# A change to a kernel

A Trainium2 kernel in Tile. Each change is traced through the code before it is run; then its result is given, and at the end why.

## The inputs

From the reference program:

~~~python
D_MODEL = 1024
BATCH = 1
SEQ = 2048
DEPTH = 1
CHUNK = 64
POOL_WIDTH = D_MODEL // 2
POOL_GROUPS = 4
POOL_GROUP_DIM = POOL_WIDTH // POOL_GROUPS
POOL_WINDOWS = (2, 4, 8, 16)
CONV_WIDTH = D_MODEL // 2
CONV_K = 31
D_FF = 4 * D_MODEL
IN_COLS = POOL_WIDTH + 2 * CONV_WIDTH + 2 * D_MODEL
EPS = 1e-6
kernel_name = "hybrid_pool_conformer_conv_gated_block"
_drawn_inputs = setup_inputs
def setup_inputs(seed: int = 0) -> dict:
    key = jax.random.key(seed)
    ks = jax.random.split(key, 20)
    L, D = DEPTH, D_MODEL
    nrm = lambda k, shape, fan_in: jax.random.normal(k, shape, jnp.float32) * (fan_in ** -0.5)
    gain = lambda k, shape: 1.0 + 0.05 * jax.random.normal(k, shape, jnp.float32)
    return {
        "x": jax.random.normal(ks[0], (BATCH, SEQ, D), jnp.float32),
        "norm_mix_pre": gain(ks[1], (L, D)),
        "w_in": nrm(ks[2], (L, D, IN_COLS), D),
        "pool_w": nrm(ks[3], (L, POOL_GROUPS, POOL_GROUP_DIM, POOL_GROUP_DIM), POOL_GROUP_DIM),
        "pool_scale": gain(ks[4], (L, POOL_WIDTH)),
        "w_pool_out": nrm(ks[5], (L, POOL_WIDTH, D), POOL_WIDTH),
        "conv_w": nrm(ks[6], (L, CONV_K, CONV_WIDTH), CONV_K),
        "conv_b": 0.02 * jax.random.normal(ks[7], (L, CONV_WIDTH), jnp.float32),
        "conv_ln_g": gain(ks[8], (L, CONV_WIDTH)),
        "conv_ln_b": 0.02 * jax.random.normal(ks[9], (L, CONV_WIDTH), jnp.float32),
        "w_conv_out": nrm(ks[10], (L, CONV_WIDTH, D), CONV_WIDTH),
        "w_o": nrm(ks[11], (L, D, D), D),
        "norm_mix_post": gain(ks[12], (L, D)),
        "norm_mlp_pre": gain(ks[13], (L, D)),
        "w_up": nrm(ks[14], (L, D, D_FF), D),
        "w_down": nrm(ks[15], (L, D_FF, D), D_FF),
        "norm_mlp_post": gain(ks[16], (L, D)),
    }
def setup_inputs(seed=0):
    import zlib
    import numpy as np
    out = dict(_drawn_inputs(seed))
    spreads = {}
    factors = {'conv_b': 3.583, 'conv_ln_b': 6.818}
    for name, (base, spread) in spreads.items():
        noise = np.random.default_rng([zlib.crc32(name.encode()), seed]).standard_normal(out[name].shape)
        drawn = base * np.exp(spread * noise) if base else spread * noise
        out[name] = __import__('jax').numpy.asarray(drawn.astype(out[name].dtype))
    for name, factor in factors.items():
        out[name] = (out[name] * factor).astype(out[name].dtype)
    return out
~~~

## The kernel

This version passes the check below. Parts that the changes do not touch are left out, as marked.

~~~python
from contextlib import ExitStack, contextmanager
import concourse.bass as bass
import concourse.tile as tile
from concourse import mybir
from concourse._compat import with_exitstack
from concourse.masks import make_identity
F32 = mybir.dt.float32
F32R = mybir.dt.float32r
I32 = mybir.dt.int32
AF = mybir.ActivationFunctionType
ALU = mybir.AluOpType
NOSYNC = mybir.DependencyInfo(mybir.DependencyClass.NoSync, mybir.DependencyReason.SCHED_ONLY)
P = 128
D = 1024
SEQ = 2048
T = 512
TB = 1024
NB = SEQ // TB
DC = D // P
CPS = DC // 2
CW = 512
CC = CW // P
TAPS = 31
DFF = 4096
SLABS = DFF // D
WINDOWS = (2, 4, 8, 16)
HALO = 16
EPS = 1e-6
AHEAD = 260
URGENT = 1500
SQ = 2.0**-24
MAGIC = float(0x5F3759DF)
C_PRE = 0
# ... lines 34 to 39 left out
C_MPOST = 40
# ... lines 41 to 46 left out
def f32(ap):
    return ap.bitcast(F32)
# ... lines 49 to 62 left out
):
    nc = tc.nc
    def pool(name, bufs, stack=ctx, **kw):
        return stack.enter_context(tc.tile_pool(name=name, bufs=bufs, **kw))
# ... lines 67 to 70 left out
    p_wr = pool("pwr", 5)
    p_ws = pool("pws", 2)
    p_wh = pool("pwh", 3)
    p_wl = pool("pwl", 3)
# ... lines 75 to 77 left out
    def nm(s):
        seq[0] += 1
        return f"{s}_{seq[0]}"
    def mk(pl, tag, dt=F32, shape=(P, TB)):
        return pl.tile(list(shape), dt, tag=tag, name=nm(tag))
    def dram(tag, shape=(P, TB), dt=F32):
        return p_dram.tile(list(shape), dt, tag=nm(tag), name=nm(tag))
    def two(ap):
        return ap.rearrange("p (c t) -> p c t", c=2)
    def per_token(ap):
        return ap.unsqueeze(1).to_broadcast([P, 2, T])
    def add(o, a, b):
        return nc.vector.tensor_tensor(o, a, b, op=ALU.add)
    def sub(o, a, b):
        return nc.vector.tensor_tensor(o, a, b, op=ALU.subtract)
    def mul(o, a, b):
        return nc.vector.tensor_tensor(o, a, b, op=ALU.mult)
    def load(o, src):
        return nc.sync.dma_start(o, src)
    marks = {}
    def mark(i):
        marks[i.ins.engine] = i.ins
        return i
    @contextmanager
    def behind():
        traced = nc.cur_bb.bb.instructions
        last, at = traced[-1], dict(marks)
        yield
        start = next(k for k in reversed(range(len(traced))) if traced[k] is last) + 1
        for i in traced[start:]:
            to = at.get(i.engine, at.get(mybir.EngineType.PE))
# ... lines 109 to 115 stand in the diff
    nc.gpsimd.memset(f32(ones), 1.0)
    inv_d = p_const.tile([P, 1], F32, tag="invd", name="inv_d")
    nc.gpsimd.memset(inv_d, 1.0 / D)
    inv_c = p_const.tile([P, 1], F32, tag="invc", name="inv_c")
    nc.gpsimd.memset(inv_c, 1.0 / CW)
    mean_c = p_const.tile([P, P], F32R, tag="meanc", name="mean_c")
# ... lines 122 to 124 left out
    vd = [dram("vd", (P, TAPS - 1 + SEQ)) for _ in range(CC)]
    ud = [dram("ud", (P, HALO + SEQ)) for _ in range(CC)]
    def clear_halos():
        for c in range(CC):
            load(vd[c][:, : TAPS - 1], zero)
            load(ud[c][:, :HALO], zero[:, :HALO])
    sad, sbd, mad, x1d = (
        {(b, c, t): dram(tag) for b in range(NB) for c in range(CPS) for t in (0, 1)}
        for tag in ("sad", "sbd", "mad", "x1d")
    )
    yd, zd, mxd = (
        {(b, c, p): dram(tag, dt=dt) for b in range(NB) for c in range(CC) for p in parts}
# ... lines 137 to 139 left out
    def col(i):
        return cst[:, i : i + 1]
    def split(src, pl, tag):
        hi = mk(pl, tag, F32R)
        lo = mk(pl, tag, F32R)
        nc.scalar.copy(hi, src)
        sub(lo, src, f32(hi))
        return hi, lo
    def split_w(src, n=TB, key=None, b=0):
        hi = mk(p_wh, "wh", F32R)
        lo = mk(p_wl, "wl", F32R)
        nc.scalar.copy(hi[:, :n], src[:, :n])
        if key is not None and b:
            load(f32(lo), lod[key])
            return hi, lo
        sub(lo[:, :n], src[:, :n], f32(hi[:, :n]))
        if key is not None:
# ... lines 157 to 164 stand in the diff
    def passes(n):
        order = [(0, k, p) for k in range(n - 1) for p in (0, 1)]
        order += [(1, k, 0) for k in range(n - 1)]
        return order + [(0, n - 1, 0), (0, n - 1, 1), (1, n - 1, 0)]
    def matmuls(ps, w, at, rhs, start=True, stop=True):
        order = passes(len(rhs))
        for n, (wp, k, xp) in enumerate(order):
            i = nc.tensor.matmul(
                ps,
                w[wp][:, (at + k) * P : (at + k + 1) * P],
                rhs[k][xp],
                start=start and n == 0,
                stop=stop and n == len(order) - 1,
                skip_group_check=True,
            )
        return i
    def psum(lab):
        return ps_mm.tile([P, TB], F32, tag="mm", name=nm(lab))
    def cell_rhs(cells):
        return [
            tuple(part[:, c * T : (c + 1) * T] for part in cell) for cell in cells for c in (0, 1)
        ]
    def product(ps, w, cells, start=True, stop=True):
        rhs = cell_rhs(cells)
        for q in (0, 1):
            mark(matmuls(ps[:, q * T : (q + 1) * T], w, 4 * q, rhs, start, stop))
    def weight_parts(src, key, b):
        raw, s = {}, {}
        def get(q):
            if q not in raw:
                raw[q] = mk(p_wr, "wr")
                load(raw[q], src[q])
            return raw[q]
        def minus(a, b, op=sub):
            o = mk(p_ws, "ws")
            op(o, a, b)
            return o
        def source(i):
            if i == 7:
                return minus(get(0), get(2))
            if i == 6:
                s[1] = minus(get(2), get(3), add)
                s[2] = minus(s[1], get(0))
                return s[2]
            if i == 5:
                return s[1]
            if i == 3:
# ... lines 212 to 218 stand in the diff
        def minus(a, b):
            o = mk(*tmp)
            sub(o, a, b)
            return o
        J = (0, 1)
        B = [(0, 0), (1, 0)], [(0, 1), (1, 1)], [(2, 0), (3, 0)], [(2, 1), (3, 1)]
        for i, cells in ((7, None), (1, B[0]), (2, B[2])):
            ops[i] = []
            for j in J:
                x = minus(raw(2 + j, 1), raw(j, 1)) if cells is None else raw(*cells[j])
                ops[i].append(split(x, pl, tag))
                yield
        t1, t2 = [], []
        ops[6] = []
        for j in J:
            t1.append(minus(raw(j, 1), raw(j, 0)))
            t2.append(minus(raw(2 + j, 1), t1[j]))
            ops[6].append(split(t2[j], pl, tag))
            yield
        ops[4] = []
        for j in J:
            ops[4].append(split(minus(raw(2 + j, 0), t2[j]), pl, tag))
            yield
        for i, cells in ((3, [raw(*c) for c in B[3]]), (5, t1)):
            ops[i] = []
            for j in J:
                ops[i].append(split(cells[j], pl, tag))
                yield
    def octet(src, key, b, ops, sink, tmp, lab, bg):
        def held(ps):
# ... lines 249 to 251 left out
        part = weight_parts(src[key], (lab, key), b)
        y = psum(lab)
        product(y, part(7), ops[7], stop=False)
# ... lines 255 to 257 left out
        product(x, part(1), ops[1], stop=False)
# ... lines 259 to 264 left out
        product(x, part(6), ops[6], start=False, stop=False)
        s2 = held(x)
        bg()
        product(y, part(4), ops[4], start=False)
        sink(1, 0, y, s2)
        bg()
        product(x, part(5), ops[5], start=False, stop=False)
        sink(1, 1, x, s7)
        bg()
        product(x, part(3), ops[3], start=False)
# ... lines 275 to 278 left out
    def root_pe(ss, inv_n):
        st = mk(ps_rb, "rb", F32, (P, T))[:, : T // P]
        for g in range(T // P):
            nc.tensor.matmul(
                st[:, g : g + 1], ss[:, g * P : (g + 1) * P], inv_n, start=True, stop=True
            )
        return st
    def root_dve(st, q=None):
# ... lines 287 to 292 left out
        else:
            t = sm("s1")
            mul(t, st, q)
            t2 = sm("s2")
# ... lines 297 to 303 left out
        for _ in range(3):
            t = sm("s1")
            mul(t, y, y)
            t2 = sm("s2")
            nc.vector.scalar_tensor_tensor(t2, t, -0.5, a, op0=ALU.mult, op1=ALU.mult)
            y2 = sm("sy")
            nc.vector.scalar_tensor_tensor(y2, t2, 1.5, y, op0=ALU.add, op1=ALU.mult)
            y = y2
        if q is not None:
            y2 = sm("sy")
            mul(y2, y, q)
            y = y2
        return y
    def spread_dve(y, tmp):
        G = T // P
        yh, yl = small("sp", G, F32R), small("sq", G, F32R)
        nc.vector.tensor_copy(yh, y)
        sub(yl, y, f32(yh))
        dg = mk(*tmp, F32R)
        for i, part in enumerate((yh, yl)):
            nc.vector.tensor_tensor(
                dg[:, i * T : (i + 1) * T].rearrange("p (g q) -> p g q", g=G),
                ident.unsqueeze(1).to_broadcast([P, G, P]),
                f32(part).unsqueeze(2).to_broadcast([P, G, P]),
                op=ALU.mult,
            )
        return dg
    def spread_pe(dg, w=None):
        rb = mk(ps_rb, "rb", F32, (P, T))
        for i in (0, 1):
            nc.tensor.matmul(
                rb, ones if w is None else w, dg[:, i * T : (i + 1) * T],
                start=(i == 0), stop=(i == 1),
            )
        return rb
    def inv_rms(ss, inv_n, tmp, q=None):
# ... lines 340 to 350 stand in the diff
        def __init__(self, tmp):
            self.tmp, self.ss = tmp, None
        def add(self, src, scale=1.0):
            sq = mk(*self.tmp)
            nc.scalar.activation(sq, src, AF.Square, scale=scale)
            if self.ss is None:
                self.ss = sq
            else:
                add(self.ss, self.ss, sq)
        def total(self):
            o = self.ss[:, :T]
            add(o, o, self.ss[:, T:])
            return o
# ... lines 364 to 372 stand in the diff
        return mk(*TR, dt)
    def window(n=TB):
        return mk(p_v, "v", F32, (P, n))
    ORDER_X = ((2, 1), (0, 1), (3, 1), (1, 1), (0, 0), (1, 0), (2, 0), (3, 0))
    def gained(dst, src, gain, c):
        for i in (0, 1):
            s = slice(i * T, (i + 1) * T)
            nc.scalar.activation(dst[:, s], src[:, s], AF.Copy, scale=col(gain + 2 * c + i))
    def lazily(make):
        kept = {}
        def get(c, t):
            if (c, t) not in kept:
                kept[c, t] = make(c, t)
            return kept[c, t]
        return get
    def load_x(b):
        x = {}
        for c, t in ORDER_X:
            x[c, t] = mk(*BIG)
# ... lines 392 to 410 stand in the diff
    def in_stats(b):
        r = mk(p_ss, "r")
        for t in (1, 0):
            sq = Squares(TR)
# ... lines 415 to 426 stand in the diff
        r_in[b] = r
    def input_parts(b, ops):
        x = load_x(b)
        r = r_in[b]
        def make(c, t):
            gained(x[c, t], x[c, t], C_PRE, c)
            mul(two(x[c, t]), two(x[c, t]), per_token(r[:, t * T : (t + 1) * T]))
            return x[c, t]
        yield from token_parts(ops, lazily(make), *BIG, TR)
    def block_out(a, b):
        if b is None:
            return a
        o = tr()
        mark(add(o, a, b))
        return o
    def glu(b, ops, bg):
        for u in (0, 1):
            sg = {}
            def sink(m, t, ps, s):
                g = block_out(ps, s)
                if m == 0:
                    sg[t] = g if s is not None else tr()
                    mark(nc.scalar.activation(sg[t], g, AF.Sigmoid))
                else:
                    sg[t, 1] = g
                if t in sg and (t, 1) in sg:
                    o = sg[t]
                    mul(o, o, sg[t, 1])
                    for i in (0, 1):
                        at = TAPS - 1 + b * TB + t * T
                        load(vd[2 * u + i][:, at : at + T], o[:, i * T : (i + 1) * T])
            octet(w_in, u, b, ops, sink, TR, "glu", bg)
    def pool_in(b, ops, bg):
        def sink(m, t, ps, s):
            o = block_out(ps, s)
            if o is ps:
                o = tr()
                mark(nc.scalar.copy(o, ps))
            for i in (0, 1):
                at = HALO + b * TB + t * T
                load(ud[2 * m + i][:, at : at + T], o[:, i * T : (i + 1) * T])
        octet(w_in, 2, b, ops, sink, TR, "pool", bg)
    def gate(b, ops, at, to, lab, bg):
        for u in (0, 1):
            def sink(m, t, ps, s):
                g = block_out(ps, s)
                o = tr() if g is ps else g
                mark(nc.scalar.activation(o, g, AF.Sigmoid))
                load(to[b, u + 2 * m, t], o)
            octet(w_in, at + u, b, ops, sink, TR, lab, bg)
    def conv_steps(b):
        sm = mk(p_ss, "sm")
        v = None
        for c in range(CC):
# ... lines 481 to 488 stand in the diff
                wk = col(C_CW + c * TAPS + k)
                if k == 0:
                    nc.vector.tensor_scalar(
                        acc, v[:, :TB], wk, col(C_CB + c), op0=ALU.mult, op1=ALU.add
                    )
                else:
                    nc.vector.scalar_tensor_tensor(
                        acc, v[:, k : k + TB], wk, acc, op0=ALU.mult, op1=ALU.add
                    )
                if k == 15 and c + 1 < CC:
                    nv = window(TAPS - 1 + TB)
                    load(nv, vd[c + 1][:, b * TB : b * TB + TAPS - 1 + TB])
                yield
            v = nv
            if c == 0:
                nc.vector.tensor_copy(sm, acc)
            else:
                add(sm, sm, acc)
# ... lines 507 to 514 stand in the diff
            y[c] = window()
            load(y[c], yd[b, c, 0])
        for t in (0, 1):
            s = slice(t * T, (t + 1) * T)
            rb = mk(ps_rb, "rb", F32, (P, T))
            nc.tensor.matmul(rb, mean_c, sh[:, s], start=True, stop=False)
# ... lines 521 to 540 stand in the diff
            yield from inv_rms_steps(
# ... lines 542 to 559 stand in the diff
                load(zd[b, c, i], f32(part))
# ... lines 561 to 579 stand in the diff
            if b == 0:
                mul(
                    s[:, HALO : HALO + w],
# ... lines 583 to 600 stand in the diff
                matmuls(ps[:, s], pw[0], g, [tuple(p[:, s] for p in hl)])
            hi, lo = tr(F32R), tr(F32R)
            nc.scalar.activation(hi, ps, AF.Copy, scale=col(C_PSC + g))
            nc.vector.scalar_tensor_tensor(
                lo, ps, col(C_PSC + g), f32(hi), op0=ALU.mult, op1=ALU.subtract
            )
            yield
            load(mxd[b, g, 0], f32(hi))
            load(mxd[b, g, 1], f32(lo))
            yield
    def fetch(d, b):
        cells = []
        for c in range(CC):
            hl = mk(*BIG, F32R), mk(*BIG, F32R)
            for p in (0, 1):
                load(f32(hl[p]), d[b, c, p])
            cells.append(hl)
# ... lines 618 to 652 stand in the diff
        o, x, rbs = {}, {}, {}
        for ts in halves:
            sq = {t: Squares(TR) for t in ts}
            for c in range(CPS):
                ws = [load_w(w_o[2 * c + i]) for i in (0, 1)]
# ... lines 658 to 667 stand in the diff
                    bg()
            for t in ts:
                for c in (2, 0, 3, 1) if t else (0, 1, 2, 3):
                    x[c, t] = mk(*BIG)
                    load(x[c, t], xt[b, c, t])
                rbs[t] = inv_rms(sq[t].total(), inv_d, TR)
        def make(c, t):
            mul(two(o[c, t]), two(o[c, t]), per_token(rbs[t]))
            add(x[c, t], x[c, t], o[c, t])
            load(x1d[b, c, t], x[c, t])
            gained(o[c, t], x[c, t], C_MPRE, c)
            return o[c, t]
        return lazily(make)
    def mlp_scale(b, buf):
        for t in (0, 1):
            sq = Squares(TR)
            x = {}
            for c in range(CPS + 1):
                if c < CPS:
                    x[c] = buf()
# ... lines 688 to 698 stand in the diff
            q2[b, t] = q
            yield
    def mlp_up(b, ops, bg):
        for u in range(2 * SLABS):
            f = {}
            def sink(m, t, ps, s):
                o = tr()
                if s is not None:
                    mark(add(o, ps, s))
                    ps = o
                mark(nc.scalar.activation(o, ps, AF.Relu))
                nc.scalar.activation(o, o, AF.Square)
                f[m, t] = o
# ... lines 712 to 739 stand in the diff
            next(gen, None)
        return bg
    def drain(gen):
        for _ in gen:
            pass
    ALL = 10000
# ... lines 746 to 755 stand in the diff
    ops = {}
# ... lines 757 to 788 stand in the diff
        def get(o, q):
# ... lines 790 to 840 stand in the diff
            if s == 0:
                acc[i, o, b] = mk(*BIG)
                mark(nc.scalar.copy(acc[i, o, b], ps))
            else:
                a = acc[i, o, b]
# ... lines 846 to 913 stand in the diff
    from concourse.bass_utils import run_bass_kernel_spmd
    g = {k: np.asarray(a)[0] for k, a in inputs.items()}
    def tiles(w):
        k, m = w.shape
        return w.reshape(k // P, P, m // P, P).transpose(2, 1, 0, 3)
    def pairs(w):
        return tiles(w).reshape(4, 2, P, 4, P).transpose(0, 2, 1, 3, 4)
    def cols(w):
        return w.reshape(-1, P).T
# ... lines 923 to 929 left out
    counts = np.stack(
        [w / np.minimum(np.arange(1, HALO + 1, dtype=np.float32), w) for w in WINDOWS]
    ).astype(np.float32)
    params = np.concatenate(
# ... lines 934 to 961 left out
    args = [nc.dram_tensor(k, a.shape, F32, kind="ExternalInput").ap() for k, a in arrays.items()]
    args.append(nc.dram_tensor("out", (NB, CPS, 2, P, TB), F32, kind="ExternalOutput").ap())
# ... lines 964 to 968 left out
~~~

## The check

Each version is built for the chip and then run in the instruction-level simulator with its race detector on. The run must end, and the outputs must be finite and agree with the reference within bounds. A version can fail by a data race, a semaphore race, a deadlock, NaN or inf, wrong values, a read of memory that it has not written, or a refusal by the build. The simulator fills memory that was never written with NaN and refuses most reads of bytes that still belong to an earlier tile. Tile gives a tile its slot at its first write; tiles of one tag take their slots in the order in which the code first writes them, while other ready work may be reordered; a deadlock over slots is found when the kernel is built. The race detector takes semaphore waits and drains, with what follows from them, as order. Queue order serves between TensorE's matmuls and transposes, except in the row-tile case below; on another engine it does not order a compute instruction's write after an earlier compute instruction's read, whatever the distance. It also counts as data races, when nothing orders them, two engines on one PSUM bank and 32-partition quadrant, reads included; two matmuls from different row tiles of one tiling mode into one bank and quadrant; and two Pool instructions in which different Q7 cores both read or both write the same 16 partitions, the cores being counted from each operand's start partition. A wait on an engine's compute instruction covers its earlier compute instructions. Most reads of SBUF or PSUM bytes last written under another tensor's name are refused, padding included.

## Change 1, to the kernel above

~~~diff
--- before.py
+++ after.py
@@ -109,7 +109,6 @@
             if to is not None:
                 tc.add_manual_dep(i, to.name, NOSYNC, reason="background")
     cst = p_const.tile([P, NCONST], F32, tag="cst", name="cst")
-    load(cst, params)
     ident = p_const.tile([P, P], F32, tag="ident", name="ident")
     make_identity(nc, ident)
     ones = p_const.tile([P, P], F32R, tag="ones", name="ones")
@@ -157,8 +156,9 @@
             lod[key] = dram("lod")
             load(lod[key], f32(lo))
         return hi, lo
+    ahead = [AHEAD]
     def load_w(src, n=TB):
-        with tc.high_priority(offset=AHEAD):
+        with tc.high_priority(offset=ahead[0]):
             raw = mk(p_wr, "wr")
             load(raw[:, :n], src)
             return split_w(raw, n)
@@ -212,7 +212,7 @@
                 return minus(get(1), s[2])
             return get({1: 0, 2: 1, 4: 3}[i])
         def part(i):
-            with tc.high_priority(offset=AHEAD):
+            with tc.high_priority(offset=ahead[0]):
                 return split_w(source(i), key=(key, i), b=b)
         return part
     def token_parts(ops, raw, pl, tag, tmp):
@@ -340,11 +340,11 @@
         with tc.high_priority(offset=URGENT):
             return spread_pe(spread_dve(root_dve(root_pe(ss, inv_n), q), tmp))
     def inv_rms_steps(ss, inv_n, tmp, got):
+        yield 1
         st = root_pe(ss, inv_n)
-        yield
+        yield 1
         dg = spread_dve(root_dve(st), tmp)
-        yield
-        yield
+        yield 1
         got(spread_pe(dg))
         yield
     class Squares:
@@ -364,9 +364,9 @@
     p_big = pool("pbig", 28)
     p_tr = pool("ptr", 8)
     early = ExitStack()
-    p_v = pool("pv", 2, early)
     p_y = pool("py", 1, early)
     p_ss = pool("pss", 1, early)
+    p_v = pool("pv", 2, early)
     BIG, TR = (p_big, "big"), (p_tr, "tr")
     W = HALO + TB
     def tr(dt=F32):
@@ -392,19 +392,20 @@
             load(x[c, t], xt[b, c, t])
         return x
     def first_parts(ops):
-        with tc.high_priority(offset=2 * URGENT):
+        r = {}
+        with tc.high_priority(offset=URGENT):
             x = load_x(0)
-        r = {}
-        for t in (1, 0):
-            sq = Squares(TR)
-            for c in (2, 0, 3, 1):
-                sq.add(x[c, t])
-            rb = inv_rms(sq.total(), inv_d, TR)
-            for c in (2, 0, 3, 1):
-                gained(x[c, t], x[c, t], C_PRE, c)
-            r[t] = rb
+            load(cst, params)
+            for t in (1, 0):
+                sq = Squares(TR)
+                for c in (2, 0, 3, 1):
+                    sq.add(x[c, t])
+                r[t] = inv_rms(sq.total(), inv_d, TR)
+                for c in (2, 0, 3, 1):
+                    gained(x[c, t], x[c, t], C_PRE, c)
         def make(c, t):
-            mul(two(x[c, t]), two(x[c, t]), per_token(r[t]))
+            with tc.high_priority(offset=URGENT):
+                mul(two(x[c, t]), two(x[c, t]), per_token(r[t]))
             return x[c, t]
         yield from token_parts(ops, lazily(make), *BIG, TR)
     r_in = {}
@@ -415,12 +416,9 @@
             for c in range(CPS):
                 x = tr()
                 load(x, xt[b, c, t])
-                yield
-                yield
+                yield 1
                 sq.add(x)
             ss = sq.total()
-            yield
-            yield
             yield from inv_rms_steps(
                 ss, inv_d, TR, lambda rb: nc.scalar.copy(r[:, t * T : (t + 1) * T], rb)
             )
@@ -481,8 +479,7 @@
             if v is None:
                 v = window(TAPS - 1 + TB)
                 load(v, vd[c][:, b * TB : b * TB + TAPS - 1 + TB])
-                yield
-                yield
+                yield 1
             nv = None
             acc = mk(p_y, "y")
             for k in range(TAPS):
@@ -507,8 +504,7 @@
             load(yd[b, c, 0], acc)
             yield
         sh, sl = split(sm, *TR)
-        yield
-        yield
+        yield 1
         mu = mk(p_y, "y")
         y = {}
         def prefetch(c):
@@ -521,20 +517,18 @@
             nc.tensor.matmul(rb, mean_c, sl[:, s], start=False, stop=True)
             nc.scalar.copy(mu[:, s], rb)
             prefetch(t)
-            yield
-        yield
+        yield 1
         ss = mk(p_ss, "sm")
         for c in range(CC):
             sub(y[c], y[c], mu)
             load(yd[b, c, 0], y[c])
             sq = ss if c == 0 else tr()
             nc.scalar.activation(sq, y[c], AF.Square)
-            yield
+            if c + 2 < CC:
+                prefetch(c + 2)
+            yield 1
             if c:
                 add(ss, ss, sq)
-            if c + 2 < CC:
-                prefetch(c + 2)
-            yield
         r = mk(p_ss, "r")
         for t in (0, 1):
             s = slice(t * T, (t + 1) * T)
@@ -542,18 +536,16 @@
                 ss[:, s], inv_c, TR, lambda rb: nc.scalar.copy(r[:, s], rb)
             )
             prefetch(t)
-        yield
-        yield
+        yield 1
         for c in range(CC):
             mul(y[c], y[c], r)
             sg, ln = tr(), tr()
             nc.scalar.activation(sg, y[c], AF.Sigmoid, scale=col(C_LG + c), bias=col(C_LB + c))
             nc.scalar.activation(ln, y[c], AF.Identity, scale=col(C_LG + c), bias=col(C_LB + c))
-            yield
-            mul(ln, ln, sg)
             if c + 2 < CC:
                 prefetch(c + 2)
-            yield
+            yield 1
+            mul(ln, ln, sg)
             hl = split(ln, *TR)
             yield
             for i, part in enumerate(hl):
@@ -561,19 +553,16 @@
             yield
     def pool_steps(b):
         pw = []
-        u = {}
-        def prefetch(g):
-            u[g] = mk(p_tr, "tr", F32, (P, W))
-            load(u[g], ud[g][:, b * TB : b * TB + W])
-        prefetch(0)
-        yield
-        yield
         for g in range(CC):
             w = WINDOWS[g]
-            s, m = u[g], 1
+            s, m = window(W), 1
+            load(s, ud[g][:, b * TB : b * TB + W])
+            u = tr()
+            load(u, ud[g][:, HALO + b * TB : HALO + b * TB + TB])
+            yield 1
             while m < w:
                 lo = HALO - (w - 2 * m)
-                s2 = mk(p_tr, "tr", F32, (P, W))
+                s2 = window(W)
                 add(s2[:, lo:], s[:, lo:], s[:, lo - m : W - m])
                 s, m = s2, 2 * m
                 yield
@@ -583,18 +572,14 @@
                     s[:, HALO : HALO + w],
                     cst[:, C_CNT + g * HALO : C_CNT + g * HALO + w],
                 )
-            t = tr()
             nc.vector.scalar_tensor_tensor(
-                t, s[:, HALO:], 1.0 / w, u[g][:, HALO:], op0=ALU.mult, op1=ALU.subtract
+                u, s[:, HALO:], 1.0 / w, u, op0=ALU.mult, op1=ALU.subtract
             )
-            if g + 1 < CC:
-                prefetch(g + 1)
             yield
-            hl = split(t, *TR)
+            hl = split(u, *TR)
             if not pw:
                 pw.append(load_w(w_pool, CW))
-            yield
-            yield
+            yield 1
             ps = psum("mix")
             for t in (0, 1):
                 s = slice(t * T, (t + 1) * T)
@@ -618,35 +603,48 @@
         return cells
     def half(cells, t):
         return [tuple(p[:, t * T : (t + 1) * T] for p in hl) for hl in cells]
+    def ahead_by_one(keys, fetch_one):
+        nxt = fetch_one(keys[0])
+        for i, k in enumerate(keys):
+            cur = nxt
+            if i + 1 < len(keys):
+                nxt = fetch_one(keys[i + 1])
+            yield k, cur
     def branch_a(b, mixed, bg):
-        for c in range(CPS):
-            w = load_w(w_po[c])
-            for t in (0, 1):
-                sg = tr()
-                load(sg, sad[b, c, t])
-                ps = psum("A")
-                for q in (0, 1):
-                    mark(matmuls(ps[:, q * T : (q + 1) * T], w, CC * q, half(mixed, t)))
-                with tc.high_priority(offset=URGENT):
-                    mark(mul(sg, ps, sg))
-                load(mad[b, c, t], sg)
-                bg()
+        def gate_of(k):
+            sg = tr()
+            load(sg, sad[(b, *k)])
+            return sg
+        keys = [(c, t) for c in range(CPS) for t in (0, 1)]
+        for (c, t), sg in ahead_by_one(keys, gate_of):
+            if t == 0:
+                w = load_w(w_po[c])
+            ps = psum("A")
+            for q in (0, 1):
+                mark(matmuls(ps[:, q * T : (q + 1) * T], w, CC * q, half(mixed, t)))
+            with tc.high_priority(offset=URGENT):
+                mark(mul(sg, ps, sg))
+            load(mad[b, c, t], sg)
+            bg()
     def merge(b, bg):
         z = fetch(zd, b)
         merged = {}
-        for c in range(CPS):
-            w = load_w(w_co[c])
-            for t in (1, 0):
-                sg, ma = tr(), tr()
-                load(sg, sbd[b, c, t])
-                load(ma, mad[b, c, t])
-                ps = psum("B")
-                for q in (0, 1):
-                    matmuls(ps[:, q * T : (q + 1) * T], w, CC * q, half(z, t))
-                mark(mul(sg, ps, sg))
-                add(sg, sg, ma)
-                merged[c, t] = split(sg, *BIG)
-                bg()
+        def gate_of(k):
+            sg, ma = tr(), tr()
+            load(sg, sbd[(b, *k)])
+            load(ma, mad[(b, *k)])
+            return sg, ma
+        keys = [(c, t) for c in range(CPS) for t in (1, 0)]
+        for (c, t), (sg, ma) in ahead_by_one(keys, gate_of):
+            if t == 1:
+                w = load_w(w_co[c])
+            ps = psum("B")
+            for q in (0, 1):
+                mark(matmuls(ps[:, q * T : (q + 1) * T], w, CC * q, half(z, t)))
+            mark(mul(sg, ps, sg))
+            add(sg, sg, ma)
+            merged[c, t] = split(sg, *BIG)
+            bg()
         return merged
     q2 = {}
     def out_proj(b, merged, halves, bg):
@@ -658,10 +656,11 @@
                 for t in ts:
                     ps = psum("wo")
                     for i in (0, 1):
-                        matmuls(
+                        i_mm = matmuls(
                             ps[:, i * T : (i + 1) * T], ws[i], 0,
                             cell_rhs([merged[k, t] for k in range(CPS)]),
                         )
+                    mark(i_mm)
                     o[c, t] = mk(*BIG)
                     sq[t].add(ps)
                     gained(o[c, t], ps, C_POST, c)
@@ -688,11 +687,11 @@
                     load(x[c], x1d[b, c, t])
                 if c:
                     sq.add(x[c - 1])
-                yield
+                yield 1
             ss = sq.total()
-            yield
+            yield 1
             st = root_pe(ss, inv_d)
-            yield
+            yield 1
             r = root_dve(st)
             q = p_const.tile([P, T // P], F32, tag=f"q{b}{t}", name=f"q{b}{t}")
             mul(q, r, r)
@@ -712,28 +711,37 @@
                 def keep(i, cell):
                     fd[b, u, i] = dram("fd")
                     load(fd[b, u, i], cell)
-                keep((m, t), o)
+                if (m, t) != (0, 1) or not b:
+                    keep((m, t), o)
                 if len(f) == 4:
                     d = tr()
                     sub(d, f[1, 1], f[0, 1])
-                    keep(3, d)
+                    keep("t3", d)
+                    if b:
+                        sub(o, o, f[0, 0])
+                        keep("t1", o)
                     e = tr()
                     add(e, d, f[0, 0])
-                    keep(2, e)
+                    keep("t2", e)
+                    if b:
+                        h = tr()
+                        sub(h, f[1, 0], e)
+                        keep("t4", h)
             octet(w_up, u, b, ops, sink, TR, "up", bg)
     def none():
         pass
     def driver(n, *gens):
         gens = list(gens)
         def bg(k=n):
+            left = k
             with behind():
-                for _ in range(k):
-                    while gens:
-                        try:
-                            next(gens[0])
+                while left and gens:
+                    left -= 1
+                    try:
+                        if next(gens[0]) and k < ALL:
                             break
-                        except StopIteration:
-                            gens.pop(0)
+                    except StopIteration:
+                        gens.pop(0)
         return bg
     def steps(gen):
         def bg():
@@ -746,10 +754,12 @@
     ops = {}
     drain(first_parts(ops))
     clear_halos()
+    ahead[0] = 45
     glu(0, ops, none)
-    conv = conv_steps(0)
-    pool_in(0, ops, driver(2, conv))
-    bg = driver(3, pool_steps(0), in_stats(1), conv)
+    ahead[0] = AHEAD
+    stats, conv = in_stats(1), conv_steps(0)
+    pool_in(0, ops, driver(2, stats))
+    bg = driver(3, pool_steps(0), stats, conv)
     gate(0, ops, 3, sad, "ga", bg)
     gate(0, ops, 5, sbd, "gb", bg)
     mixed = fetch(mxd, 0)
@@ -757,32 +767,75 @@
     parts = input_parts(1, ops)
     branch_a(0, mixed, steps(parts))
     drain(parts)
-    pool_in(1, ops, driver(3, conv))
-    bg = driver(3, pool_steps(1), conv)
+    pooled, conv1 = pool_steps(1), conv_steps(1)
+    bg = driver(4, conv, pooled)
+    glu(1, ops, bg)
+    pool_in(1, ops, bg)
     gate(1, ops, 3, sad, "ga", bg)
     gate(1, ops, 5, sbd, "gb", bg)
-    glu(1, ops, bg)
-    bg(ALL)
-    merged = merge(0, none)
-    raw = out_proj(0, merged, ((1, 0),), none)
+    with behind():
+        drain(conv)
+    bg = driver(2, pooled, conv1)
+    merged = merge(0, bg)
+    raw = out_proj(0, merged, ((1, 0),), driver(6, pooled, conv1))
+    with behind():
+        drain(pooled)
     mixed = fetch(mxd, 1)
     ops = {}
     parts = token_parts(ops, raw, *BIG, TR)
     branch_a(1, mixed, steps(parts))
     drain(parts)
-    bg = driver(3, mlp_scale(0, window), conv_steps(1))
+    bg = driver(3, conv1, mlp_scale(0, window))
     mlp_up(0, ops, bg)
+    with behind():
+        drain(conv1)
     bg(ALL)
     early.close()
     p_fo = pool("pfo", 5)
+    def fo(dt=F32):
+        return mk(p_fo, "fo", dt)
     merged = merge(1, none)
     raw = out_proj(1, merged, ((1,), (0,)), none)
     ops = {}
     drain(token_parts(ops, raw, *BIG, TR))
-    bg = driver(1, mlp_scale(1, lambda: mk(p_fo, "fo")))
+    acc = {}
+    LAST = SLABS - 1
+    DOWN = (5, 6, 1, 3, 7, 4, 2)
+    sums, lows = {}, {}
+    def last_weights():
+        def fetch_one(k):
+            o, i = k
+            got = [fo()]
+            load(got[0], w_down[2 * LAST + o, {5: 2, 6: 0, 1: 0, 3: 1, 7: 0, 4: 3, 2: 1}[i]])
+            if i in (5, 7):
+                got.append(fo())
+                load(got[1], w_down[2 * LAST + o, {5: 3, 7: 2}[i]])
+            return got
+        s = None
+        keys = [(o, i) for o in (0, 1) for i in DOWN]
+        for (o, i), got in ahead_by_one(keys, fetch_one):
+            yield 1
+            t = got[0]
+            if i == 5:
+                add(t, t, got[1])
+            if i == 7:
+                sub(t, t, got[1])
+            if i == 6:
+                sub(t, s, t)
+            if i == 3:
+                sub(t, t, s)
+            if i in (5, 6, 3, 7):
+                sums[i, o] = dram("sums")
+                load(sums[i, o], t)
+            if i in (5, 6):
+                s = t
+            hi, lo = split(t, *TR)
+            yield 1
+            lows[i, o] = dram("lows")
+            load(lows[i, o], f32(lo))
+    bg = driver(1, mlp_scale(1, fo), last_weights())
     mlp_up(1, ops, bg)
     bg(ALL)
-    acc = {}
     def weights_down(s):
         raw = lambda o, q: w_down[2 * s + o, q]
         held = {}
@@ -790,51 +843,66 @@
             t = mk(p_wr, "wr")
             load(t, raw(o, q))
             return t
+        def source(i, o):
+            if i == 5:
+                t = held[o] = mk(p_ws, "ws")
+                add(t, get(o, 2), get(o, 3))
+                return t
+            if i == 6:
+                t = held[o]
+                sub(t, t, get(o, 0))
+                return t
+            if i == 3:
+                t = held[o]
+                sub(t, get(o, 1), t)
+                return t
+            if i == 7:
+                t = mk(p_ws, "ws")
+                sub(t, get(o, 0), get(o, 2))
+                return t
+            return get(o, {1: 0, 2: 1, 4: 3}[i])
         def part(i, o):
             with tc.high_priority(offset=AHEAD):
-                if i == 5:
-                    t = held[o] = mk(p_ws, "ws")
-                    add(t, get(o, 2), get(o, 3))
-                    return split_w(t)
-                if i == 6:
-                    t = held[o]
-                    sub(t, t, get(o, 0))
-                    return split_w(t)
-                if i == 3:
-                    t = held[o]
-                    sub(t, get(o, 1), t)
-                    return split_w(t)
-                if i == 7:
-                    t = mk(p_ws, "ws")
-                    sub(t, get(o, 0), get(o, 2))
-                    return split_w(t)
-                return split_w(get(o, {1: 0, 2: 1, 4: 3}[i]))
+                if s < LAST:
+                    return split_w(source(i, o))
+                if (i, o) in sums:
+                    t = mk(p_wr, "wr")
+                    load(t, sums[i, o])
+                else:
+                    t = source(i, o)
+                hi, lo = mk(p_wh, "wh", F32R), mk(p_wl, "wl", F32R)
+                nc.scalar.copy(hi, t)
+                load(f32(lo), lows[i, o])
+                return hi, lo
         return part
-    TOK = {
-        7: (3, None),
-        1: ((0, 0), None),
-        2: ((1, 0), None),
-        6: (2, None),
-        4: ((1, 0), 2),
-        5: ((0, 1), (0, 0)),
-        3: ((1, 1), None),
-    }
-    def down_product(s, i, b, w, bg=None):
+    def token_cells(s, i, b):
+        a, m = {
+            7: ("t3", None),
+            1: ((0, 0), None),
+            2: ((1, 0), None),
+            6: ("t2", None),
+            4: ((1, 0), "t2"),
+            5: ((0, 1), (0, 0)),
+            3: ((1, 1), None),
+        }[i]
+        if b and m is not None:
+            a, m = {4: "t4", 5: "t1"}[i], None
         with tc.high_priority(offset=AHEAD):
             cells = []
             for j in (0, 1):
                 u = 2 * s + j
-                a, m = TOK[i]
                 t = tr()
                 load(t, fd[b, u, a])
                 if m is not None:
                     t2 = tr()
                     load(t2, fd[b, u, m])
                     sub(t, t, t2)
-                hi, lo = mk(p_fo, "fo", F32R), tr(F32R)
+                hi, lo = fo(F32R), tr(F32R)
                 nc.scalar.copy(hi, t)
                 sub(lo, t, f32(hi))
                 cells.append((hi, lo))
+        return cells
+    def down_product(s, i, b, w, cells, bg=None):
         for o in (0, 1):
             ps = psum("down")
             product(ps, w[o], cells)
@@ -846,68 +914,91 @@
                 mark(add(a, a, ps))
             if bg is not None:
                 bg()
-    def finish_half(b, t, y):
-        sq = Squares(TR)
-        for c in range(CPS):
-            sq.add(y[c], SQ)
-            yield
-        ss = sq.total()
-        yield
-        st = root_pe(ss, inv_d)
-        yield
-        dg = spread_dve(root_dve(st, q2[b, t]), TR)
-        yield
-        rb = spread_pe(dg)
-        x = {}
-        for c in range(CPS + 1):
-            if c < CPS:
-                x[c] = tr()
-                load(x[c], x1d[b, c, t])
-                gained(y[c], y[c], C_MPOST, c)
-                yield
-            if c:
-                mul(two(y[c - 1]), two(y[c - 1]), per_token(rb))
-                add(x[c - 1], x[c - 1], y[c - 1])
-                load(out[b, c - 1, t], x[c - 1])
-                yield
-    DOWN = (5, 6, 1, 3, 7, 4, 2)
-    for s in range(SLABS - 1):
-        part = weights_down(s)
-        for i in DOWN:
+    class Finish:
+        def __init__(self, b, t):
+            self.b, self.t, self.sq, self.x = b, t, Squares(TR), {}
+        def cell(self, c, y):
+            self.sq.add(y, SQ)
+            gained(y, y, C_MPOST, c)
+            x = tr()
+            load(x, x1d[self.b, c, self.t])
+            self.x[c] = x, y
+        def root(self):
+            yield 1
+            st = root_pe(self.ss, inv_d)
+            yield 1
+            dg = spread_dve(root_dve(st, q2[self.b, self.t]), TR)
+            yield 1
+            self.rb = spread_pe(dg)
+            yield 1
+        def finish(self, c):
+            x, y = self.x.pop(c)
+            mul(two(y), two(y), per_token(self.rb))
+            add(x, x, y)
+            load(out[self.b, c, self.t], x)
+    def finish_steps(b, t, y):
+        f = Finish(b, t)
+        for c in y:
+            f.cell(c, y[c])
+            yield 1
+        f.ss = f.sq.total()
+        yield from f.root()
+        for c in y:
+            f.finish(c)
+            yield 1
+    jobs = [(s, i, b) for s in range(LAST) for i in DOWN for b in range(NB)]
+    jobs += [(LAST, i, b) for b in range(NB) for i in DOWN]
+    left, y, part = [], {}, {}
+    fin = None
+    nxt = token_cells(*jobs[0])
+    for n, (s, i, b) in enumerate(jobs):
+        if i == DOWN[0] and (s == LAST or b == 0):
+            part = weights_down(s)
+        if s == LAST or b == 0:
             w = [part(i, o) for o in (0, 1)]
-            for b in range(NB):
-                down_product(s, i, b, w)
-    left = []
-    for b in range(NB):
-        part = weights_down(SLABS - 1)
-        y = {}
-        for i in DOWN:
-            w = [part(i, o) for o in (0, 1)]
-            bg = driver(3, *left)
-            down_product(SLABS - 1, i, b, w, bg)
+        cells = nxt
+        if n + 1 < len(jobs):
+            nxt = token_cells(*jobs[n + 1])
+        def A(k):
+            return acc[k, o, b]
+        for o in (0, 1):
+            if s == LAST and i == 3:
+                add(A(6), A(6), A(1))
+                add(A(5), A(5), A(6))
+                add(A(3), A(3), A(5))
+            if s == LAST and i == 4:
+                add(A(7), A(7), A(6))
+                add(A(4), A(4), A(7))
+                add(A(2), A(2), A(1))
+        def bg():
+            with behind():
+                for g in list(left):
+                    if next(g, None) is None:
+                        left.remove(g)
+        if fin is not None:
             for o in (0, 1):
-                A = lambda k: acc[k, o, b]
-                if i == 1:
-                    add(A(6), A(6), A(1))
-                    add(A(5), A(5), A(6))
-                    add(A(2), A(2), A(1))
-                if i == 3:
-                    add(A(3), A(3), A(5))
-                    y[o, 1] = A(3)
-                if i == 7:
-                    add(A(5), A(5), A(7))
-                    y[o + 2, 1] = A(5)
-                    add(A(7), A(7), A(6))
-                if i == 4:
-                    add(A(4), A(4), A(7))
-                    y[o + 2, 0] = A(4)
-                if i == 2:
-                    y[o, 0] = A(2)
-            if i == 7:
-                left.append(finish_half(b, 1, {c: y[c, 1] for c in range(CPS)}))
-        left.append(finish_half(b, 0, {c: y[c, 0] for c in range(CPS)}))
-    for gen in left:
-        drain(gen)
+                fin.cell(o + 2, acc[4, o, b])
+        down_product(s, i, b, w, cells, bg if s == LAST else None)
+        if s != LAST:
+            continue
+        if i == 7:
+            for o in (0, 1):
+                add(A(5), A(5), A(7))
+            half = {o: acc[3, o, b] for o in (0, 1)} | {o + 2: acc[5, o, b] for o in (0, 1)}
+            left.append(finish_steps(b, 1, half))
+        if i == 4 and b == NB - 1:
+            fin = Finish(b, 0)
+        if i == 2 and b < NB - 1:
+            half = {o + 2: acc[4, o, b] for o in (0, 1)} | {o: acc[2, o, b] for o in (0, 1)}
+            left.append(finish_steps(b, 0, half))
+    for g in left:
+        drain(g)
+    for o in (0, 1):
+        fin.cell(o, acc[2, o, b])
+    fin.ss = fin.sq.total()
+    drain(fin.root())
+    for c in (2, 3, 0, 1):
+        fin.finish(c)
 def kernel(**inputs):
     import numpy as np
     import concourse.bacc as bacc
~~~

### Trace

1. Hunks in order.
- `load(cst, params)` moves into `first_parts`; a list `ahead` feeds `load_w` and `weight_parts`.
- `inv_rms_steps`, `in_stats`, `conv_steps` and `mlp_scale` yield 1 at pause points; `conv_steps` prefetches earlier.
- `p_v` is opened after `p_y` and `p_ss`.
- `first_parts` gets new priorities.
- `pool_steps` takes its windows from tag "v" (2 slots) and `u` from "tr".
- `ahead_by_one` prefetches gates in `branch_a` and `merge`; `out_proj` marks its matmul.
- `mlp_up` stores "t1".."t4"; `driver` stops on a true yield.
- The main sequence moves `glu(1)` forward and puts background work under `merge` and `out_proj`.
- `last_weights` writes DRAM `sums` and `lows`, using "fo" (5) and "tr" (8).
- The down phase becomes `jobs`, with `token_cells` one job ahead and `Finish` holding its `x` in "tr".

2. `cst`: who writes it before a read? The first printed reader is `gained(..., C_PRE, c)`, after `load(cst, params)` in the same block. `ident`, `ones` and `clear_halos` do not read it. Closed.

3. Tag "v", 2 slots. In `pool_steps`, `add(s2, s, s)` holds two; the next `s2` takes the slot of the window whose last read was the previous add. Do pool and conv windows meet? `driver` advances only `gens[0]`: `pool_steps(0)` ends before `conv` starts, `drain(conv)` stands before `driver(2, pooled, conv1)`, and `conv1` precedes `mlp_scale(0, window)`. In `conv_steps`, `prefetch(c + 2)` follows the last read of `y[c]` in all three places. Closed.

4. Does `pooled` read `ud` before `pool_in(1)` stores it? It starts only when `conv` is exhausted. `conv` has 1 + 4 * 32 = 129 yields in the tap phase alone. Part of `octet` is left out; with about seven `bg()` calls an octet, roughly 24 steps fall under `gate(0)`, 56 under `glu(1)` and 28 under `pool_in(1)`, in all near 108. The statistics tail is still ahead as well. No fault follows.

5. `pool_steps(0)` before `fetch(mxd, 0)`: hand-run at three steps a call with breaks, it ends in the twelfth call. The rest of `stats` needs about eight more of some 28. Closed on that count.

6. `mlp_up` with b = 1. The last sink is taken as (0, 1), because product 3 is last and (1, 0) and (1, 1) are sunk before it. `d` = f11 - f01 is formed before `sub(o, o, f[0, 0])` overwrites f01. "t4" = f10 - "t2" matches old entry 4, and "t1" matches entry 5. The raw (0, 1) cell for b = 1 is skipped, and `token_cells` reads "t1" instead. Closed.

7. `last_weights`. Live "fo" peaks at i = 3: `s`, `t`, and two for i = 7, so 4 of 5. The formulas match `source`: 5 gives B2 + B3, 6 gives `s` - B0, 3 gives B1 - `s`, 7 gives B0 - B2. `bg(ALL)` completes all 14 keys before the down phase. Closed.

8. Down phase, "fo": two `hi` for the current job and two for the next, 4 of 5. Closed.

9. Down phase, tag "tr": `p_tr = pool("ptr", 8)`. Users are `t`, `t2` and `lo` in `token_cells`, the square tiles of `Squares(TR)`, `x = tr()` in `Finish.cell`, and `dg` from `spread_dve(..., TR)`. `Finish.cell` keeps `self.x[c] = x, y`, and the last read of each `x` is in `finish(c)`, which needs `self.rb` and so `dg`. Are eight slots enough? `bg()` is called after each `o`, twice a job, and advances every generator in `left` once.

10. First generator g1 is appended after job (3, 7, 0).
- Job (3, 4, 0): cell 0 takes `ss` and x0; cell 1 takes a temporary and x1.
- Job (3, 2, 0): prefetch for (3, 5, 1) leaves two `lo`; cells 2 and 3 take x2 and x3. Just after x2, the live set is two old `lo`, two new `lo`, `ss`, x0, x1, x2: exactly 8.
- After that job: `ss`, x0..x3 and two `lo`, 7 live. g2 is appended, because `i == 2 and b < NB - 1`.

11. Job (3, 5, 1). Prefetch for (3, 6, 1) writes `t` as the eighth and then `lo` as a ninth. Is this stuck? The two current `lo` are released by this job's `product` matmuls, which need no later "tr" tile. The scheduler may run those first, so this place gets through.
Its two `bg()` calls: g1 does `total()` and the first yield of `root`, then `root_pe`, which lets `ss` go. g2 runs cell 2 (`ss'`, x'2) and cell 3 (a temporary, x'3).

12. Job (3, 6, 1). Before its `bg()`, `nxt = token_cells(3, 1, 1)` writes, in code order, `t`, `lo`, `t`, `lo`. Tiles that no earlier work can release:
- x0, x1, x2, x3, waiting for g1's `finish`: 4
- `ss'`, waiting for g2's `total()` after its cell 1: 1
- x'2 and x'3, waiting for g2's `finish`: 2
That is 7, even with every older `lo`, temporary and `ss` gone. `load(t, fd[...])` takes the eighth slot. `sub(lo, t, f32(hi))` then needs a slot for `lo` while still reading `t`: nine tiles.

13. Can reordering help, as in step 11? x0..x3 need `rb`, which needs `dg`. g1 writes `dg = spread_dve(...)` only in the next `bg()`, after this prefetch in the code, and it has tag "tr". Tiles of one tag are first written in code order, so `dg` waits behind this `lo`. `ss'` needs g2's cells 0 and 1, whose square tiles have the same tag and come later still. `t` needs `lo`. `high_priority` cannot pass that order. The cycle is `lo` -> slot of x0 -> `rb` -> `dg` -> `lo`, and holds on every schedule.

14. The removed `finish_half` wrote `x[c] = tr()` only after `rb` was traced, and released each one a step later. Four `x` before `dg` are therefore new.

15. Remaining places. `merge` holds two gate pairs plus at most two or so background tiles, within 8. `branch_a` holds `t1`, `t2`, a temporary and two gates, within 8. In the tail, `fin` only comes after the stuck point. The final sums are consistent: i = 3 builds A(3) from 1, 6, 5; i = 4 builds A(4) and A(2). No value fault shows.

16. Weighing: the values trace correctly and reads are preceded by writes, but tag "tr" needs nine tiles in job (3, 6, 1), with the only releases lying behind the waiting allocation. The cycle over slots is certain and is met while the kernel is built, before any simulation. The forecast is a deadlock.

Verdict before the run: it deadlocks (chance of passing: 5 in 100).

### Result

The version deadlocked.

~~~text
DeadlockException: Deadlock detected!
Tile wh_3419_16100 (needed by I-16102, InstTensorCopy from kernel.py::874) is waiting for a slot of tag 'wh' of pool 'pwh' (bufs=3); all of that tag's slots are held by wh_3401_16006, wh_3404_16012, wh_3416_16094.
Tile wl_3420_16101 (needed by I-16103, InstDMACopy from kernel.py::96) is waiting for a slot of tag 'wl' of pool 'pwl' (bufs=3); all of that tag's slots are held by wl_3402_16007, wl_3405_16013, wl_3417_16095.
Tile tr_3371_15889 (needed by I-15891, InstTensorTensor from kernel.py::92) is waiting for a slot of tag 'tr' of pool 'ptr' (bufs=8); all of that tag's slots are held by tr_3322_15654, tr_3325_15687, tr_3340_15744, tr_3343_15777, tr_3357_15830, tr_3358_15834, tr_3362_15872, tr_3369_15886.
Tile wr_3480_16405 (needed by I-16406, InstDMACopy from kernel.py::96) is waiting for a slot of tag 'wr' of pool 'pwr' (bufs=5); all of that tag's slots are held by wr_3418_16098, wr_3448_16220, wr_3451_16226, wr_3462_16304, wr_3465_16310.
If the tiles on a line above must be live at the same time, raise bufs= for their tag or give some of them another tag.
  line 1055, in kernel: with tile.TileContext(nc) as tc:
~~~

## Trying a fix

Step 12 found it: `tr_3371` is the first `lo` of the prefetch in job (3, 6, 1), and the eight listed slots are x0 to x3, `ss'`, x'2, x'3 and `t` (`tr_3369`). The `wh`, `wl` and `wr` lines follow. Each `x` must be written after its `rb`.

~~~diff
--- before.py
+++ after.py
@@ -917,11 +917,13 @@
     class Finish:
         def __init__(self, b, t):
-            self.b, self.t, self.sq, self.x = b, t, Squares(TR), {}
+            self.b, self.t, self.sq, self.y = b, t, Squares(TR), {}
         def cell(self, c, y):
             self.sq.add(y, SQ)
             gained(y, y, C_MPOST, c)
+            self.y[c] = y
+        def fetch(self, c):
             x = tr()
             load(x, x1d[self.b, c, self.t])
-            self.x[c] = x, y
+            return x
         def root(self):
             yield 1
@@ -932,6 +934,6 @@
             self.rb = spread_pe(dg)
             yield 1
-        def finish(self, c):
-            x, y = self.x.pop(c)
+        def finish(self, c, x):
+            y = self.y.pop(c)
             mul(two(y), two(y), per_token(self.rb))
             add(x, x, y)
@@ -944,6 +946,6 @@
         f.ss = f.sq.total()
         yield from f.root()
-        for c in y:
-            f.finish(c)
+        for c, x in ahead_by_one(list(y), f.fetch):
+            f.finish(c, x)
             yield 1
     jobs = [(s, i, b) for s in range(LAST) for i in DOWN for b in range(NB)]
@@ -997,7 +999,8 @@
         fin.cell(o, acc[2, o, b])
     fin.ss = fin.sq.total()
+    xs = {c: fin.fetch(c) for c in (2, 3, 0, 1)}
     drain(fin.root())
     for c in (2, 3, 0, 1):
-        fin.finish(c)
+        fin.finish(c, xs[c])
 def kernel(**inputs):
     import numpy as np
~~~

In job (3, 6, 1) the prefetch now meets two current `lo`, `ss'` and its own tiles, seven at most. Later peaks stay at seven or so: four `lo`, `ss'` and two `x`. The tail holds `ss`, four `x` and `dg`, six. The risk is the PSUM tag "rb", which needs two slots where g1 and g2 overlap; its count is left out but likely two. Values from the earlier phases are still unrun. Chance of passing: 80 in 100.

The patched version passed the check.

The run confirms that later `x` tiles free tag "tr" and that no value, race or "rb" fault was hidden; it was not run on a chip. The patch cures the fault. It gives up loading all four `x` ahead of `root` in `finish_steps`.

"Each `x` must be written after its `rb`" is false: the patch's own tail fetches `xs` before `drain(fin.root())`. The two "rb" slots were a guess at left-out lines.

## Why change 1 failed

The rule that decides the case is stated in the check: tiles of one tag are first written in the order in which the code writes them. Before the change two things protected these lines: `x[c] = tr()` stood after `rb = spread_pe(dg)`, and `driver(3, *left)` advanced only `gens[0]`, so two halves never held "tr" tiles part-way together.

On a chip. The build stops while the instructions are being ordered, so no program exists and nothing reaches a chip.

The trace in hindsight. The decisive step is 12, with 13.

False steps:
- Step 3: `prefetch(c + 2)` "in all three places". The changed `conv_steps` prints it in two, the square loop and the output loop; the other calls are `prefetch(t)`.
- Step 14: "released each one a step later". In `finish_half`, x0 was finished two yields after its load and x1 three, with two x live.
- Step 15: "at most two or so background tiles" was a guess. `split(u, *TR)` keeps `u`, `hi` and `lo` live, three, so seven with two gate pairs.

Steps 4 and 5 rested on left-out octet lines. The first result settled only the "tr" doubt; the patched version then built and ran, so the values, the order of `ud` reads and the other tags passed too.

To carry over. When a per-cell tile is first written before the reduction that releases it, count all holders of its tag, including prefetched tiles and a second generator, at each point before the reduction's own tile of that tag is first written.
